# A change to a kernel

A Trainium2 kernel in raw Bass. Each change is traced through the code before it is run; then its result is given, and at the end why.

## The inputs

From the reference program:

~~~python
D_MODEL = 2048
BATCH = 1
SEQ = 256
DEPTH = 2
CHUNK = 64
EXPAND = 2
D_INNER = EXPAND * D_MODEL
HEAD_DIM = 128
N_HEADS = D_INNER // HEAD_DIM
N_LEFT_CHUNKS = 8
BAND = (N_LEFT_CHUNKS + 1) * CHUNK
REL_CLIP = 256
N_REL = 2 * REL_CLIP + 1
Q_BLOCK = 128
N_A_LAYERS = DEPTH // 2
N_B_LAYERS = DEPTH - N_A_LAYERS
EPS = 1e-6
NEG_INF = -1e30
N_META = 16
D_MIX = D_MODEL
CONV_W = D_MIX // 4
CONV_K = 31
HEAD_DIM_2 = 64
N_HEADS_2 = (D_MIX // 2) // HEAD_DIM_2
N_KV = 4
GROUP = N_HEADS_2 // N_KV
ATT_W = N_HEADS_2 * HEAD_DIM_2
KV_W = N_KV * HEAD_DIM_2
WINDOW = 128
BLOCK = 128
ROT_DIM = HEAD_DIM_2 // 4
ROPE_THETA = 500000.0
LRU_W = D_MIX // 4
LRU_HEADS = 8
LRU_HEAD_DIM = LRU_W // LRU_HEADS
LRU_CONV_K = 4
LRU_C = 8.0
IN_WIDTHS = (CONV_W, CONV_W, CONV_W,
             ATT_W, KV_W, KV_W, ATT_W,
             LRU_W, LRU_W)
IN_TOTAL = sum(IN_WIDTHS)
OUT_IN = CONV_W + ATT_W + LRU_W
LN_EPS = 1e-5
DEEPNORM_ALPHA = (2.0 * DEPTH) ** 0.25
NEG_INF_2 = -1e30
def setup_inputs(seed=0):
    out = dict(first_inputs(seed))
    for name, value in second_inputs(seed + 1).items():
        if name != "x":
            out[name + "_2"] = value
    return out
def setup_inputs(seed=0):
    import zlib
    import numpy as np
    out = dict(_drawn_inputs(seed))
    spreads = {}
    factors = {'a_norm': 8.0,
     'a_rel_bias': 8.0,
     'kv_norm': 8.0,
     'f_w': 2.912,
     'b_norm': 8.0,
     'final_norm': 2.888,
     'ln_in_g_2': 2.863,
     'conv_dw_b_2': 8.0,
     'conv_ln_g_2': 52.633,
     'conv_ln_b_2': 52.553,
     'conv_pw_b_2': 38.531,
     'attn_sinks_2': 48.367,
     'lru_conv_b_2': 8.0,
     'lru_ba_2': 200.0,
     'lru_bx_2': 64.0,
     'ln_in_b_2': 4.008}
    for name, (base, spread) in spreads.items():
        noise = np.random.default_rng([zlib.crc32(name.encode()), seed]).standard_normal(out[name].shape)
        drawn = base * np.exp(spread * noise) if base else spread * noise
        out[name] = __import__('jax').numpy.asarray(drawn.astype(out[name].dtype))
    for name, factor in factors.items():
        out[name] = (out[name] * factor).astype(out[name].dtype)
    return out
~~~

## The kernel

This version passes the check below. Parts that the changes do not touch are left out, as marked.

~~~python
from contextlib import ExitStack
import concourse.bass as bass
from concourse import mybir
import numpy as np
F32 = mybir.dt.float32
F32R = mybir.dt.float32r
ALU = mybir.AluOpType
ACT = mybir.ActivationFunctionType
AX_X = mybir.AxisListType.X
P = 128
D = 2048
KT = D // P
S = 256
META = 16
T = S + META
INNER = 4096
HEADS = INNER // P
PAIRS = HEADS // 2
UNIT_N = 256
PIECES = 4
PK = KT // PIECES
QKVG = 4
OUT_N = D // UNIT_N
EPS = 1e-6
LN_EPS = 1e-5
NEG = -1e30
SCALE = float(P) ** -0.5
CHUNK = 64
REL = 513
UNITS_ATT = QKVG * PAIRS
UNITS_OUT = 2 * OUT_N
UNIT0 = {"A": 0, "B": UNITS_ATT + UNITS_OUT}
OUTPUT0 = {"A": 0, "B": UNITS_ATT + OUT_N}
DEPTH = 2
HD = 64
HEADS_2 = 16
PAIRS_2 = HEADS_2 // 2
KV_HEADS = 4
ROT = 16
TAPS = 31
TAPS_PADDED = 33
CT = 4
COL = {"val": 0, "glu": 512, "c_gate": 1024, "q": 1536, "k": 2560, "v": 2816, "a_gate": 3072, "r_x": 4096,
# ... lines 44 to 46 left out
LAYER_VECTORS = ["ln_post_g", "ln_post_b", "conv_dw_b", "conv_ln_g", "conv_ln_b", "conv_pw_b", "lru_conv_b", "lru_ba",
                 "lru_bx", "lru_lambda", "lru_conv_w"]
VEC = {"ln_post_g": 0, "ln_post_b": 16, "conv_dw_b": 32, "conv_ln_g": 36, "conv_ln_b": 40, "conv_pw_b": 44,
       "lru_conv_b": 48, "lru_ba": 52, "lru_bx": 56, "lru_lambda": 60, "lru_conv_w": 64}
VEC_ROWS = 80
CONV_ROWS = TAPS * CT
CONV_D = CT * P
ALPHA = (2.0 * DEPTH) ** 0.25
LRU_C = 8.0
# ... lines 56 to 101 left out
    def __init__(self, tensor):
        self.tensor, self.at = tensor, 0
    def take(self, *shape):
        n = int(np.prod(shape))
        flat = self.tensor[:, self.at:self.at + n]
        self.at += n
        assert self.at <= self.tensor.shape[1], self.at
        if len(shape) == 1:
            return flat
        names = "abc"[:len(shape)]
        sizes = {x: s for x, s in zip(names, shape)}
        return flat.rearrange(f"p ({' '.join(names)}) -> p {' '.join(names)}", **sizes)
class Steps:
    def __init__(self, engine, sem):
        self.engine, self.sem, self.base, self.done = engine, sem, 0, 0
    def start(self, base):
        self.base, self.done = base, 0
    def __call__(self, instruction):
        instruction.then_inc(self.sem, 1)
        self.done += 1
        self.engine.wait_ge(self.sem, self.base + self.done)
VECTORS = ["a_norm", "b_norm", "kv_norm", "final_norm", "ln_in_g_2", "ln_in_b_2"]
def build_program(nc, io, const_at):
    with ExitStack() as ctx:
        def sb(name, shape, dt=F32):
            return ctx.enter_context(nc.sbuf_tensor(name, shape, dt))
        def sem(name):
            return ctx.enter_context(nc.semaphore(name))
# ... lines 130 to 138 left out
        proj = ctx.enter_context(nc.psum_tensor("proj", [P, 4, 512], F32))
        ps_s = ctx.enter_context(nc.psum_tensor("ps_s", [P, 2, 512], F32))
        ps_t = ctx.enter_context(nc.psum_tensor("ps_t", [P, 2, 512], F32))
        cum_dram = nc.dram_tensor("cumulative_log_forget", (HEADS, S), F32).ap()
        ident, ones = consts[:, 0:P], consts[:, P:2 * P]
        x1 = x_res[:, :, META:T]
        h_q = operand[:, 0:KT * 512].rearrange("p (k n) -> p k n", n=512)
        h_kv = operand[:, KT * 512:2 * KT * 512].rearrange("p (k n) -> p k n", n=512)
        gated = operand[:, 0:2 * KT * 512].rearrange("p (k n) -> p k n", n=512)
# ... lines 148 to 169 left out
        before = p_t.rearrange("p a b -> p (a b)")
# ... lines 171 to 253 left out
        h_split = sem("h_split")
# ... lines 255 to 280 left out
        og_done = sem("og_done")
        og_hi = sem("og_hi")
        og_split = sem("og_split")
# ... lines 284 to 355 left out
        copied_out_dve = sem("copied_out_dve")
        w_of = {
            "A": [io["a_w_in"][0][:, c * INNER:(c + 1) * INNER] for c in range(QKVG)],
            "B": [io["b_w_in"][0][:, 0:INNER], io["kv_w"][:, 0:INNER], io["kv_w"][:, INNER:2 * INNER],
                  io["b_w_in"][0][:, INNER:2 * INNER]],
# ... lines 361 to 363 left out
        def gain(vector, k):
            column = VECTORS.index(vector) * KT + k
            return gains[:, column:column + 1]
        pair0 = {"A": 0, "B": PAIRS}
        block = ctx.enter_context(nc.Block())
        @block.sync
        def _(sp):
            def load_unit(unit, w, row0, column):
                for s in range(PIECES):
                    sp.wait_ge(pieces_split, unit * PIECES + s + 1)
                    rows = w[row0 + s * PK * P:row0 + (s + 1) * PK * P, :]
                    src = rows.rearrange("(k p) n -> p k n", p=P)[:, :, bass.ds(column, UNIT_N)]
                    sp.dma_start(w_raw[:, s], src).then_inc(raw_landed[s], 16)
            sp.dma_start(x_in, io["x"][0].rearrange("(t p) n -> p t n", p=P)).then_inc(x_landed, 16)
            load_unit(0, w_of["A"][0], 0, 0)
            c = io["shape_constants"]
            for dst, name in ((consts[:, 0:P], "ident"), (consts[:, P:2 * P], "ones"), (tri, "tri"),
                              (masks["A"], "mask_a"), (masks["B"], "mask_b")):
                at, n = const_at[name]
                sp.dma_start(dst, c[:, at:at + n]).then_inc(consts_in, 16)
            for v, name in enumerate(VECTORS):
                src = io[name]
                src = src[0] if len(src.shape) == 2 else src
                sp.dma_start(vec_rows[v * KT:(v + 1) * KT, :],
                             src.rearrange("(k p) -> k p", p=P)).then_inc(consts_in, 16)
            sp.dma_start(fw, io["f_w"].rearrange("(k p) n -> p k n", p=P)).then_inc(consts_in, 16)
            for t in range(2):
                sp.dma_start(fb[:, t, :], io["f_b"].rearrange("(a n) -> a n", a=1).to_broadcast([P, HEADS]))\
                  .then_inc(consts_in, 16)
            def load_pair(phase, i, last):
                unit = UNIT0[phase] + QKVG * i
                n = pair0[phase] + i
                sp.wait_ge(bias_ready, n + 1)
                if phase == "A":
                    rb = io["a_rel_bias"]
                    src = bass.AP(rb.tensor, rb.offset + 2 * i * REL + (REL - 2 * S + P), [[1, P], [REL, 2], [1, S]])
                else:
                    src = bass.AP(cum_dram.tensor, 2 * i * S, [[0, P], [S, 2], [1, S]])
                sp.dma_start(bias_raw, src).then_inc(bias_landed, 16)
                for c in (1, 2, 3):
                    load_unit(unit + c, w_of[phase][c], 0, i * UNIT_N)
                if not last:
                    load_unit(unit + QKVG, w_of[phase][0], 0, (i + 1) * UNIT_N)
            for phase in phases:
                if phase == "B":
                    load_unit(UNIT0[phase], w_of[phase][0], 0, 0)
                    sp.wait_ge(cum_copied, 1)
                    sp.dma_start(cum_dram, cum_row).then_inc(cum_stored, 16)
                    sp.wait_ge(cum_stored, 16)
                with sp.Fori(0, PAIRS - 1) as i:
                    load_pair(phase, i, False)
                load_pair(phase, PAIRS - 1, True)
                with sp.Fori(0, OUT_N) as j:
                    for half in range(2):
                        load_unit(UNIT0[phase] + UNITS_ATT + 2 * j + half, w_out_of[phase], half * D, j * UNIT_N)
            sp.wait_ge(og_split, 16)
            sp.dma_start(meta_in, io["meta_tokens_2"]).then_inc(meta_landed, 16)
            load_unit(UNIT_2, io["w_in_2"][0], 0, COL["val"])
            sp.wait_ge(x_normed, 2)
            for dst, name in ((mask_2, "mask_2"), (cos, "cos"), (sin, "sin"), (perm, "perm"),
                              (spread.rearrange("p a b -> p (a b)"), "spread")):
                at, n = const_at[name]
                sp.dma_start(dst, io["shape_constants"][:, at:at + n]).then_inc(consts_2_in, 16)
            w_in = io["w_in_2"].rearrange("l d n -> (l d) n")
            w_out = io["w_out_2"].rearrange("l d n -> (l d) n")
            def load_rows(unit, w, row0, column):
                for s in range(PIECES):
                    sp.wait_ge(pieces_split, unit * PIECES + s + 1)
                    rows = w[bass.ds(row0 + s * PK * P, PK * P), :]
                    src = rows.rearrange("(k p) n -> p k n", p=P)[:, :, bass.ds(column, UNIT_N)]
                    sp.dma_start(w_raw[:, s], src).then_inc(raw_landed[s], 16)
            with sp.Fori(0, DEPTH) as l:
# ... lines 436 to 444 left out
                for j in (1, 2, 3):
                    load_rows(u0 + j, w_in, l * D, UNIT_N * j)
                load_rows(u0 + U_K, w_in, l * D, COL["k"])
                load_rows(u0 + U_V, w_in, l * D, COL["v"])
                for first, column, count in ((U_Q, COL["q"], 4), (U_RX, COL["r_x"], 2), (U_CGATE, COL["c_gate"], 2),
                                             (U_AGATE, COL["a_gate"], 4), (U_RGATE, COL["r_gate"], 2)):
                    with sp.Fori(0, count) as j:
                        load_rows(u0 + first + j, w_in, l * D, column + j * UNIT_N)
                u = u0 + U_SMALL
                for s in range(2):
                    sp.wait_ge(pieces_split, u * PIECES + s + 1)
                    src = io["conv_pw_w_2"][bass.ds(l, 1)].rearrange("a (k p) n -> p (a k) n", p=P)
                    sp.dma_start(w_raw[:, s], src[:, :, s * UNIT_N:(s + 1) * UNIT_N]).then_inc(raw_landed[s], 16)
                for s in range(2, 4):
                    sp.wait_ge(pieces_split, u * PIECES + s + 1)
                    src = io["lru_blocks"][bass.ds(l, 1)].rearrange("a p t n -> p (a t) n")
                    sp.dma_start(w_raw[:, s, 0:2], src[:, 2 * s - 4:2 * s - 2, :]).then_inc(raw_landed[s], 16)
                with sp.Fori(0, OUT_N) as j:
                    load_rows(u0 + U_OUT + j, w_out, l * D, j * UNIT_N)
                load_rows(u0 + UNITS_2, w_in, l * -D + (DEPTH - 1) * D, COL["val"])
            for c in range(4):
                for t in range(2):
                    sp.wait_ge(copied_out_dve if t == 0 else copied_out_act, c + 1)
                    sp.dma_start(io["out"][0, t * P:(t + 1) * P, c * 512:(c + 1) * 512],
                                 out_rows[:, t, c * 512:(c + 1) * 512]).then_inc(out_stored, 16)
# ... lines 470 to 509 left out
            def affine_half(n, g, b):
                for c in range(4):
                    pool.wait_ge(ln_scaled, 4 * n + c + 1)
                    rows = slice(4 * c + 2, 4 * c + 4)
                    over_rows = [a[:, rows].unsqueeze(2).to_broadcast([P, 2, T]) for a in (g, b)]
                    pool.tensor_tensor(x_res[:, rows, :], x_res[:, rows, :], over_rows[0], ALU.mult).then_inc(affine_scaled, 1)
                    pool.wait_ge(affine_scaled, 4 * n + c + 1)
                    pool.tensor_tensor(x_res[:, rows, :], x_res[:, rows, :], over_rows[1], ALU.add).then_inc(affine_pool, 1)
# ... lines 518 to 541 left out
                def tap_of(column):
                    return vec[:, column:column + CT].unsqueeze(2).to_broadcast([P, CT, T])
# ... lines 544 to 556 left out
        def _(act):
            act.sem_inc(s_added, 1)
            act.sem_inc(o_2_taken, 1)
            def split_hi(unit, s):
                piece = unit * PIECES + s
                act.wait_ge(raw_landed[s], 16 * unit + 16)
                act.wait_ge(pieces_used, piece + 1)
                act.activation(w_hi[:, s], w_raw[:, s], ACT.Copy).then_inc(hi_ready, 1)
            def copy_half(last_unit, output, bank, scale=1.0):
                act.wait_ge(pieces_used, PIECES * (last_unit + 2))
                act.wait_ge(proj_free, output + 2)
                act.activation(part, proj[:, 2 * bank:2 * bank + 2, S:512], ACT.Copy, scale=scale)\
                   .then_inc(half_copied, 1)
            def root_of(n):
                act.wait_ge(mean_ready, n + 1)
                act.activation(root, part[:, 0, :], ACT.Sqrt).then_inc(root_ready, 1)
            def h_his(r, vector, dst):
                for c in range(4):
                    act.wait_ge((normed_dve, normed_pool)[c % 2], 2 * r + c // 2 + 1)
                    for k in range(4 * c, 4 * c + 4):
                        m = act.activation(dst[:, k, 0:S], y_norm[:, k, :], ACT.Identity, scale=gain(vector, k))
                    m.then_inc(h_hi, 1)
            act.wait_ge(consts_in, 16 * (5 + len(VECTORS) + 3))
            act.activation(fw_hi[:], fw, ACT.Copy).then_inc(fw_hi_ready, 1)
            for s in range(PIECES):
                split_hi(0, s)
            for j in range(KT // 2):
                act.wait_ge(x_copied, j + 1)
                if j >= 1:
                    act.wait_ge(sumsq_ready, j)
                act.activation(squares, x1[:, 2 * j:2 * j + 2, :], ACT.Square).then_inc(squared, 1)
            def pair(phase, i, last):
                n = pair0[phase] + i
                unit = UNIT0[phase] + QKVG * i
                output = OUTPUT0[phase] + QKVG * i
                for s in range(PIECES):
                    split_hi(unit + 2, s)
                copy_half(unit + 1, output + 1, 1)
                for s in range(PIECES):
                    split_hi(unit + 3, s)
                copy_half(unit + 2, output + 2, 0)
                split_hi(unit + 4, 0)
                split_hi(unit + 4, 1)
                act.wait_ge(negmax_ready, n + 1)
                for h in range(2):
                    for t, (a, b) in enumerate(((0, P), (P, 384))):
                        act.activation(scores[:, h, a:b], scores[:, h, a:b], ACT.Exp, bias=row_max[:, t, h:h + 1],
                                       accum_out=row_sum[:, t, h:h + 1]).then_inc(exp_done, 1)
                split_hi(unit + 4, 2)
                split_hi(unit + 4, 3)
                copy_half(unit + 3, output + 3, 1, scale=0.5)
                act.wait_ge(turned, n + 1)
                act.activation(p_t, ps_t[:, :, 0:384], ACT.Copy).then_inc(pt_ready, 1)
                act.wait_ge(proj_free, output + 3 + 3)
                act.activation(tanh_g, g_t, ACT.Tanh).then_inc(tanh_done, 1)
                if not last:
                    for s in range(PIECES):
                        split_hi(unit + 5, s)
                    copy_half(unit + 4, output + 4, 0, scale=SCALE)
            def gated_hi(phase, c):
                act.activation(gated[:, 4 * c:4 * c + 4, 0:S], og[:, 4 * c:4 * c + 4, :], ACT.Copy).then_inc(og_hi, 1)
            for phase in phases:
                r = phases.index(phase)
                root_of(r)
                if phase == "A":
                    act.wait_ge(vec_copied, 1)
                    h_his(r, "a_norm", h_q)
                else:
                    h_his(r, "b_norm", h_q)
                    h_his(r, "kv_norm", h_kv)
                    act.wait_ge(gate_exp_in, 1)
                    act.activation(gate_t, gate_u, ACT.Exp, scale=-1.0).then_inc(gate_exp, 1)
                for s in range(PIECES):
                    split_hi(UNIT0[phase] + 1, s)
                copy_half(UNIT0[phase], OUTPUT0[phase], 0, scale=SCALE)
                with act.Fori(0, PAIRS - 1) as i:
                    pair(phase, i, False)
                pair(phase, PAIRS - 1, True)
                unit = UNIT0[phase] + UNITS_ATT
                og0 = pair0[phase]
                for c in range(4):
                    act.wait_ge(og_done, og0 + 2 * c + 3)
                    gated_hi(phase, c)
                    split_hi(unit + 1, c)
                act.wait_ge(og_done, og0 + PAIRS + 1)
                for c in range(4, 8):
                    gated_hi(phase, c)
                    split_hi(unit + 2, c - 4)
                def out_update(phase, j, bank):
                    unit = UNIT0[phase] + UNITS_ATT + 2 * j
                    output = OUTPUT0[phase] + UNITS_ATT + j
                    copy_half(unit + 1, output, bank)
                    act.wait_ge(x_updated, 8 * phases.index(phase) + j + 1)
                    act.activation(squares, x1[:, bass.ds(2 * j, 2), :], ACT.Square).then_inc(squared, 1)
                out_update(phase, 0, 0)
                with act.Fori(0, (OUT_N - 2) // 2) as m:
                    for jj in range(2):
                        j = 2 * m + 1 + jj
                        u = unit + 2 * j
                        for half in range(2):
                            for s in range(PIECES):
                                split_hi(u + 1 + half, s)
                        out_update(phase, j, (1 + jj) % 2)
                j = OUT_N - 1
                u = unit + 2 * j
                for half in range(2):
                    for s in range(PIECES):
                        split_hi(u + 1 + half, s)
                out_update(phase, j, 1)
            root_of(2)
# ... lines 667 to 682 left out
            layer_norm(0, g, b)
            def copy_output(unit, output, bank, dst, scale=1.0):
                act.wait_ge(pieces_used, PIECES * (unit + 2))
                act.wait_ge(proj_free, output + 2)
                act.activation(dst, proj[:, 2 * bank:2 * bank + 2, 0:T], ACT.Copy, scale=scale).then_inc(proj_free, 1)
            def hi_of(dst, src):
                act.activation(dst, src, ACT.Copy).then_inc(y_hi_ready, 1)
            with act.Fori(0, DEPTH) as l:
# ... lines 691 to 698 left out
                for j in range(4):
                    for s in range(PIECES):
                        split_hi(u0 + j + 1, s)
                    copy_output(u0 + j, o0 + j, j % 2, slots[:, 2 * j:2 * j + 2, :], 0.5)
                act.wait_ge(proj_free, o0 + 4 + 2)
                act.activation(tanh_2, slots[:, 4:8, :], ACT.Tanh).then_inc(glu_tanh, 1)
                act.wait_ge(conv_in, l + 1)
                for j in range(4, 10):
                    for s in range(PIECES):
                        split_hi(u0 + j + 1, s)
                    dst = k_raw if j == U_K else v_raw if j == U_V else slots[:, 8 + 2 * (j - U_Q):10 + 2 * (j - U_Q), :]
                    copy_output(u0 + j, o0 + j, j % 2, dst)
                def exponentials(n):
                    act.wait_ge(neg_max_ready, n + 1)
                    for h in range(2):
                        act.activation(s2[:, h, 0:145], s2[:, h, 0:145], ACT.Exp, bias=neg_max[:, 0, h:h + 1],
                                       accum_out=sums_2[:, 0, h:h + 1])
                        act.activation(s2[:, h, 145:418], s2[:, h, 145:418], ACT.Exp, bias=neg_max[:, 1, h:h + 1],
                                       accum_out=sums_2[:, 1, h:h + 1])
                        m = act.activation(sm[0:META, h, :], sm[0:META, h, :], ACT.Exp, bias=neg_max[0:META, 2, h:h + 1],
                                           accum_out=sums_2[0:META, 2, h:h + 1])
                    m.then_inc(exp_2_done, 1)
# ... lines 721 to 741 left out
                def gate_tanhs(count, src):
                    if count:
                        act.wait_ge(gate_used, 5 * l + count)
                    act.activation(tanh_2, src, ACT.Tanh).then_inc(gate_tanh, 1)
# ... lines 746 to 824 left out
        def _(pe):
            pe.sem_inc(pieces_used, PIECES)
            pe.sem_inc(o_2_done, 1)
            def multiply(unit, bank, rhs, first=True, last=True, chunk_wait=None):
                for s in range(PIECES):
                    pe.wait_ge(pieces_split, unit * PIECES + s + 1 + PIECES)
                    if chunk_wait is not None:
                        chunk_wait(s)
                    for kk in range(PK):
                        k = s * PK + kk
                        for t in range(2):
                            cols = slice(t * P, (t + 1) * P)
                            end = k == KT - 1
                            pe.matmul(proj[:, 2 * bank + t, :], w_hi[:, s, kk, cols], rhs[:, k, :],
                                      start=first and k == 0, stop=False)
                            m = pe.matmul(proj[:, 2 * bank + t, 0:S], w_lo[:, s, kk, cols], rhs[:, k, 0:S],
                                          start=False, stop=last and end)
                    m.then_inc(pieces_used, 1)
            def norm_sum(n, ready):
                pe.wait_ge(sumsq_ready, ready)
                pe.matmul(ps_t[:, 0, 0:S], ones, sumsq[:, 0, :], start=True, stop=False)
                pe.matmul(ps_t[:, 0, 0:S], ones, sumsq[:, 1, :], start=False, stop=True).then_inc(norm_summed, 1)
            pe.wait_ge(consts_in, 16 * (5 + len(VECTORS) + 3))
            pe.transpose(ps_s[:, 0, 0:len(VECTORS) * KT], vec_rows[0:len(VECTORS) * KT, :],
                         ident[0:len(VECTORS) * KT, 0:len(VECTORS) * KT]).then_inc(vec_turned, 1)
            pe.wait_ge(x_landed, 16)
            for j in range(KT // 2):
# ... lines 852 to 858 left out
                m.then_inc(x_turned, 1)
            def pair(phase, i, last):
                n = pair0[phase] + i
                unit = UNIT0[phase] + QKVG * i
                output = OUTPUT0[phase] + QKVG * i
                other = h_q if phase == "A" else h_kv
                pe.wait_ge(proj_free, output + 2)
                multiply(unit + 1, 1, other)
                pe.wait_ge(proj_free, output + 3)
                multiply(unit + 2, 0, other)
                pe.wait_ge(proj_free, output + 4)
                pe.wait_ge(og_done, n + 1)
                for h in range(2):
                    pe.matmul(ps_s[:, h, 0:P], q_t[:, h, 0:P], k_t[:, h, 0:P], start=True, stop=True)
                    m = pe.matmul(ps_s[:, h, P:384], q_t[:, h, P:S], k_t[:, h, :], start=True, stop=True)
                m.then_inc(scores_done, 1)
                multiply(unit + 3, 1, h_q)
                pe.wait_ge(proj_free, output + 5)
                pe.wait_ge(p_ready, n + 1)
                for h in range(2):
                    for c in range(3):
                        pe.transpose(ps_t[:, h, c * P:(c + 1) * P], scores[:, h, (0, P, 2 * P)[c]:(0, P, 2 * P)[c] + P], ident)
                    for t in range(2):
                        m = pe.transpose(ps_s[:, h, t * P:(t + 1) * P], v_t[:, h, t * P:(t + 1) * P], ident)
                m.then_inc(turned, 1)
                if not last:
                    pe.wait_ge(proj_free, output + 5)
                    multiply(unit + 4, 0, h_q)
                    values(n)
            def values(n):
                pe.wait_ge(pt_ready, n + 1)
                pe.wait_ge(v_tok_ready, n + 1)
                for h in range(2):
                    pe.matmul(ps_s[:, h, 0:S], v_tok[:, h, 0:P], p_t[:, h, 0:S], start=True, stop=False)
                    m = pe.matmul(ps_s[:, h, P:S], v_tok[:, h, P:S], p_t[:, h, S:384], start=False, stop=True)
                m.then_inc(o_done, 1)
            def gates():
                pe.wait_ge(fw_split, 1)
                for t in range(2):
                    for k in range(KT):
                        hi = h_kv[:, k, t * P:(t + 1) * P]
                        lo = h_kv[:, k, S + t * P:S + (t + 1) * P]
                        pe.matmul(ps_t[:, 0, t * HEADS:(t + 1) * HEADS], hi, fw_hi[:, k, :], start=k == 0, stop=False)
                        pe.matmul(ps_t[:, 0, t * HEADS:(t + 1) * HEADS], hi, fw_lo[:, k, :], start=False, stop=False)
                        m = pe.matmul(ps_t[:, 0, t * HEADS:(t + 1) * HEADS], lo, fw_hi[:, k, :], start=False, stop=k == KT - 1)
                m.then_inc(z_done, 1)
                pe.wait_ge(logf_ready, 1)
                pe.matmul(ps_s[:, 0, 0:HEADS], tri, gate[:, 0, :], start=True, stop=True)
                pe.matmul(ps_s[:, 0, HEADS:2 * HEADS], ones, gate[:, 0, :], start=True, stop=False)
                pe.matmul(ps_s[:, 0, HEADS:2 * HEADS], tri, gate[:, 1, :], start=False, stop=True)
                pe.matmul(ps_s[0:HEADS, 1, 0:P], gate[:, 0, :], tri, start=True, stop=True)
                pe.matmul(ps_s[0:HEADS, 1, P:S], gate[:, 0, :], ones, start=True, stop=False)
                pe.matmul(ps_s[0:HEADS, 1, P:S], gate[:, 1, :], tri, start=False, stop=True).then_inc(cum_done, 1)
            for phase in phases:
                r = phases.index(phase)
                norm_sum(r, 8 * (r + 1))
                h0 = 0 if phase == "A" else 4
                pe.wait_ge(proj_free, OUTPUT0[phase] + 1)
                multiply(UNIT0[phase], 0, h_q, chunk_wait=lambda s: pe.wait_ge(h_split, h0 + s + 1))
                if phase == "B":
                    pe.wait_ge(h_split, 12)
                    gates()
                with pe.Fori(0, PAIRS - 1) as i:
                    pair(phase, i, False)
                pair(phase, PAIRS - 1, True)
                def halves(j, bank, peeled=False):
                    unit = UNIT0[phase] + UNITS_ATT + 2 * j
                    pe.wait_ge(proj_free, OUTPUT0[phase] + UNITS_ATT + j + 1)
                    wait = (lambda s: pe.wait_ge(og_split, 8 * r + s + 1)) if peeled else None
                    multiply(unit, bank, gated[:, 0:KT], last=False, chunk_wait=wait)
                    if peeled:
                        values(pair0[phase] + PAIRS - 1)
                    wait = (lambda s: pe.wait_ge(og_split, 8 * r + 4 + s + 1)) if peeled else None
                    multiply(unit + 1, bank, gated[:, KT:2 * KT], first=False, chunk_wait=wait)
                halves(0, 0, peeled=True)
                with pe.Fori(0, (OUT_N - 2) // 2) as m:
                    for jj in range(2):
                        halves(2 * m + 1 + jj, (1 + jj) % 2)
                halves(OUT_N - 1, 1)
            norm_sum(2, 24)
            pe.wait_ge(meta_landed, 16)
            for k in range(KT):
                m = pe.transpose(ps_s[:, 0, k * META:(k + 1) * META], meta_in[:, k * P:(k + 1) * P], ident[0:META, 0:META])
            m.then_inc(meta_turned, 1)
            def layer_norm_sums(n, summable):
                pe.wait_ge(ln_summable, summable)
                pe.matmul(ps_t[:, 0, 0:T], ones, ln_sums[:, 0, :], start=True, stop=False)
                pe.matmul(ps_t[:, 0, 0:T], ones, ln_sums[:, 1, :], start=False, stop=True).then_inc(ln_summed, 1)
                for c in range(4):
                    pe.wait_ge(ln_squared, 4 * n + c + 1)
                    for k in range(4):
                        m = pe.matmul(ps_t[:, 1, 0:T], ones, ln_sq[c % 2][:, k, :], start=c + k == 0, stop=c + k == 6)
                    m.then_inc(ln_sq_used, 1)
            layer_norm_sums(0, 1)
            def products(bank, t, s, kk, cols, hi, lo, first, last):
                out = proj[:, 2 * bank + t, 0:T]
                pe.matmul(out, w_hi[:, s, kk, cols], hi, start=first, stop=False)
                pe.matmul(out, w_hi[:, s, kk, cols], lo, start=False, stop=False)
                return pe.matmul(out, w_lo[:, s, kk, cols], hi, start=False, stop=last)
            def multiply_piece(unit, bank, s, hi, lo, chunk_wait=None):
                pe.wait_ge(pieces_split, unit * PIECES + s + 1 + PIECES)
                if chunk_wait is not None:
                    chunk_wait(s)
                for kk in range(PK):
                    k = s * PK + kk
                    for t in range(2):
                        m = products(bank, t, s, kk, slice(t * P, (t + 1) * P), hi[:, k, :], lo[:, k, :], k == 0, k == KT - 1)
                m.then_inc(pieces_used, 1)
            def multiply_2(unit, output, bank, hi, lo, chunk_wait=None):
                pe.wait_ge(proj_free, output + 1)
                for s in range(PIECES):
                    multiply_piece(unit, bank, s, hi, lo, chunk_wait)
            with pe.Fori(0, DEPTH) as l:
                u0 = UNIT_2 + UNITS_2 * l
# ... lines 973 to 977 left out
                for j in range(U_K):
                    wait = (lambda s: pe.wait_ge(in_split, 4 * l + s + 1)) if j == 0 else None
                    multiply_2(u0 + j, o0 + j, j % 2, in_hi, in_lo, wait)
                multiply_2(u0 + U_K, o0 + U_K, 0, in_hi, in_lo)
                multiply_2(u0 + U_V, o0 + U_V, 1, in_hi, in_lo)
                pe.wait_ge(consts_2_in, 16 * 5)
                for r in range(2):
                    if r == 0:
                        pe.wait_ge(proj_free, o0 + U_K + 3)
                    else:
                        pe.wait_ge(k_spread_ready, KV_HEADS * l + 2)
                    for e, banks in ((0, ps_s), (1, ps_t)):
# ... lines 990 to 1003 left out
                def turn_probabilities(n):
                    pe.wait_ge(p_2_ready, n + 1)
                    pe.wait_ge(o_2_taken, n + 1)
                    for h in range(2):
                        pe.transpose(ps_t[:, h, 0:P], s2[:, h, META:144], ident)
                        pe.transpose(ps_t[:, h, P:2 * P], s2[:, h, 162:290], ident)
                        pe.transpose(ps_t[:, h, 2 * P:3 * P], s2[:, h, 290:418], ident)
                        pe.transpose(ps_s[0:META, h, 0:META], sm[0:META, h, 0:META], ident[0:META, 0:META])
                        pe.transpose(ps_s[0:META, h, META:144], s2[:, h, 0:META], ident)
                        m = pe.transpose(ps_s[0:META, h, 144:T], s2[:, h, 146:162], ident)
                    m.then_inc(turned_2, 1)
                def head_values(n):
                    pe.wait_ge(pt2_ready, n + 1)
                    pe.wait_ge(ptm_ready, n + 1)
                    for h in range(2):
                        out = ps_t[HD * h:HD * h + HD, 0, :]
                        pe.matmul(out[:, 0:T], v_now[0:META, 0, :], ptm[0:META, h, :], start=True, stop=False)
                        pe.matmul(out[:, META:T], v_now[:, 1, :], pt2[:, h, 0:2 * P], start=False, stop=False)
                        m = pe.matmul(out[:, META + P:T], v_now[:, 2, :], pt2[:, h, 2 * P:3 * P], start=False, stop=True)
                    m.then_inc(o_2_done, 1)
# ... lines 1024 to 1082 left out
                splits = (5, 5, 5, 6)
                multiply_2(u0 + U_OUT, o0 + O_OUT, 0, y_hi, y_lo, lambda s: pe.wait_ge(y_split, 6 * l + splits[s]))
                with pe.Fori(0, (OUT_N - 2) // 2) as m3:
                    for jj in range(2):
# ... lines 1087 to 1090 left out
            for c in range(4):
                pe.wait_ge(affine_act, 4 * DEPTH + c + 1)
                pe.wait_ge(affine_pool, 4 * DEPTH + c + 1)
                for t in range(2):
                    bank = (2 * c + t) % 4
                    if c >= 2:
                        pe.wait_ge(copied_out_dve if t == 0 else copied_out_act, c - 1)
                    for kk in range(4):
                        m = pe.transpose(proj[:, bank, kk * P:(kk + 1) * P],
# ... lines 1100 to 1102 left out
        def _(dve):
# ... lines 1104 to 1107 left out
            dve.sem_inc(bias_ready, 1)
            def split_lo(unit, s):
                dve.wait_ge(hi_ready, unit * PIECES + s + 1)
                dve.tensor_tensor(w_lo[:, s], w_raw[:, s], w_hi[:, s].bitcast(F32), ALU.subtract).then_inc(pieces_split, 1)
            def take_output(output, bank, dst, scale=1.0):
                dve.wait_ge(half_copied, output + 1)
                dve.scalar_tensor_tensor(dst, proj[:, 2 * bank:2 * bank + 2, 0:S], scale, part, ALU.mult, ALU.add)\
                   .then_inc(proj_free, 1)
            def refine(rstd, mean, spare):
                step(dve.tensor_tensor(spare, mean, rstd, ALU.mult))
                step(dve.scalar_tensor_tensor(spare, spare, -0.5, rstd, ALU.mult, ALU.mult))
                return dve.scalar_tensor_tensor(rstd, spare, 1.5, rstd, ALU.add, ALU.mult)
            def reciprocal_root(n):
                dve.wait_ge(norm_summed, n + 1)
                dve.tensor_scalar(part[:, 0, :], ps_t[:, 0, 0:S], 1.0 / D, EPS, ALU.mult, ALU.add).then_inc(mean_ready, 1)
                dve.wait_ge(root_ready, n + 1)
                step(dve.reciprocal(rstd, root))
                refine(rstd, part[:, 0, :], part[:, 1, :]).then_inc(rstd_ready, 1)
                dve.wait_ge(rstd_ready, n + 1)
            def normed():
                for c in (0, 2):
                    dve.tensor_tensor(y_norm[:, 4 * c:4 * c + 4, :], x1[:, 4 * c:4 * c + 4, :],
                                      rstd.unsqueeze(1).to_broadcast([P, 4, S]), ALU.mult).then_inc(normed_dve, 1)
            def h_los(count, vector, dst):
                for c in range(4):
                    dve.wait_ge(h_hi, 4 * count + c + 1)
                    for k in range(4 * c, 4 * c + 4):
                        m = dve.scalar_tensor_tensor(dst[:, k, S:512], y_norm[:, k, :], gain(vector, k),
                                                     dst[:, k, 0:S].bitcast(F32), ALU.mult, ALU.subtract)
                    m.then_inc(h_split, 1)
            dve.memset(eps[:, 0:1], EPS).then_inc(dve_step, 1)
            dve.memset(eps[:, 1:2], LN_EPS).then_inc(dve_step, 1)
# ... lines 1140 to 1160 left out
            dve.tensor_tensor(sumsq, sumsq, squares, ALU.add).then_inc(sumsq_ready, 1)
            def pair(phase, i, last):
                n = pair0[phase] + i
                unit = UNIT0[phase] + QKVG * i
                output = OUTPUT0[phase] + QKVG * i
                for s in range(PIECES):
                    split_lo(unit + 2, s)
                take_output(output + 1, 1, k_t)
                for s in range(PIECES):
                    split_lo(unit + 3, s)
                take_output(output + 2, 0, v_t)
                dve.wait_ge(scores_done, n + 1)
                dve.wait_ge(bias_ready, n + 2)
                dve.tensor_tensor(scores, ps_s[:, :, 0:384], bias, ALU.add).then_inc(s_added, 1)
                split_lo(unit + 4, 0)
                dve.wait_ge(s_added, n + 2)
                dve.tensor_reduce(row_max[:, 0, :], scores[:, :, 0:P], AX_X, ALU.max)
                dve.tensor_reduce(row_max[:, 1, :], scores[:, :, P:384], AX_X, ALU.max).then_inc(maxed, 1)
                dve.wait_ge(maxed, n + 1)
                dve.tensor_scalar(row_max, row_max, -1.0, None, ALU.mult).then_inc(negmax_ready, 1)
                split_lo(unit + 4, 1)
                dve.wait_ge(exp_done, 4 * n + 4)
                dve.reciprocal(row_sum, row_sum).then_inc(recip_ready, 1)
                dve.wait_ge(recip_ready, n + 1)
                for h in range(2):
                    for t, (a, b) in enumerate(((0, P), (P, 384))):
                        m = dve.tensor_scalar(scores[:, h, a:b], scores[:, h, a:b], row_sum[:, t, h:h + 1], None, ALU.mult)
                m.then_inc(p_ready, 1)
                split_lo(unit + 4, 2)
                split_lo(unit + 4, 3)
                take_output(output + 3, 1, g_t, scale=0.5)
                dve.wait_ge(turned, n + 1)
                dve.tensor_copy(v_tok, ps_s[:, :, 0:S]).then_inc(v_tok_ready, 1)
                if not last:
                    split_lo(unit + 5, 0)
                dve.wait_ge(tanh_done, n + 1)
                dve.scalar_tensor_tensor(tanh_g, tanh_g, 1.0, g_t, ALU.add, ALU.mult).then_inc(silu_ready, 1)
                if not last:
                    for s in range(1, PIECES):
                        split_lo(unit + 5, s)
                    take_output(output + 4, 0, q_t, scale=SCALE)
                    gate_heads(n, 2 * i)
            def gate_heads(n, head):
                dve.wait_ge(o_done, n + 1)
                dve.wait_ge(silu_ready, n + 1)
                dve.tensor_tensor(og[:, bass.ds(head, 2), :], ps_s[:, :, 0:S], tanh_g, ALU.mult).then_inc(og_done, 1)
            def forget_gates():
                dve.wait_ge(z_done, 1)
                step(dve.tensor_tensor(gate, ps_t[:, 0, 0:2 * HEADS].rearrange("p (t h) -> p t h", t=2), fb, ALU.add))
                dve.scalar_tensor_tensor(gate_u, gate, -1.0, gate, ALU.mult, ALU.max).then_inc(gate_exp_in, 1)
                step(dve.tensor_scalar(gate, gate, 0.0, None, ALU.min))
                dve.wait_ge(gate_exp, 1)
                step(dve.tensor_scalar(gate_u, gate_t, 2.0, None, ALU.add))
                step(dve.reciprocal(gate_u, gate_u))
                step(dve.tensor_tensor(gate_t, gate_t, gate_u, ALU.mult))
                step(dve.tensor_tensor(gate_u, gate_t, gate_t, ALU.mult))
                step(dve.tensor_scalar(cum, gate_u, 1.0 / 19, None, ALU.mult))
                for c in range(8, 0, -1):
                    step(dve.scalar_tensor_tensor(cum, cum, 1.0 / (2 * c + 1), gate_u, ALU.add, ALU.mult))
                step(dve.scalar_tensor_tensor(cum, cum, 1.0, gate_t, ALU.add, ALU.mult))
                dve.scalar_tensor_tensor(gate, cum, -2.0, gate, ALU.mult, ALU.add).then_inc(logf_ready, 1)
                dve.wait_ge(cum_done, 1)
                dve.tensor_copy(cum, ps_s[:, 0, 0:2 * HEADS].rearrange("p (t h) -> p t h", t=2))
                dve.tensor_scalar(cum_row, ps_s[0:HEADS, 1, 0:S], -1.0, None, ALU.mult).then_inc(cum_copied, 1)
            for phase in phases:
                r = phases.index(phase)
                reciprocal_root(r)
                normed()
                if phase == "A":
                    h_los(0, "a_norm", h_q)
                else:
                    h_los(1, "b_norm", h_q)
                    h_los(2, "kv_norm", h_kv)
                    forget_gates()
                for s in range(PIECES):
                    split_lo(UNIT0[phase] + 1, s)
                take_output(OUTPUT0[phase], 0, q_t, scale=SCALE)
                with dve.Fori(0, PAIRS - 1) as i:
                    pair(phase, i, False)
                pair(phase, PAIRS - 1, True)
                unit = UNIT0[phase] + UNITS_ATT
                def gated_lo(c):
                    dve.wait_ge(og_hi, 8 * r + c + 1)
                    chunk = slice(4 * c, 4 * c + 4)
                    dve.tensor_tensor(gated[:, chunk, S:512], og[:, chunk, :], gated[:, chunk, 0:S].bitcast(F32), ALU.subtract)\
                       .then_inc(og_split, 1)
                for c in range(4):
                    gated_lo(c)
                    split_lo(unit + 1, c)
                gate_heads(pair0[phase] + PAIRS - 1, 2 * (PAIRS - 1))
                for c in range(4, 8):
                    gated_lo(c)
                    split_lo(unit + 2, c - 4)
                def out_update(j, bank):
                    output = OUTPUT0[phase] + UNITS_ATT + j
                    take_output(output, bank, v_t)
                    dve.wait_ge(proj_free, output + 3)
                    xs = x1[:, bass.ds(2 * j, 2), :]
                    dve.tensor_tensor(xs, xs, v_t, ALU.add).then_inc(x_updated, 1)
                    dve.wait_ge(squared, 8 * (r + 1) + j + 1)
                    dve.tensor_tensor(sumsq, sumsq, squares, ALU.add).then_inc(sumsq_ready, 1)
                step(dve.memset(sumsq, 0.0))
                out_update(0, 0)
                with dve.Fori(0, (OUT_N - 2) // 2) as m:
                    for jj in range(2):
                        j = 2 * m + 1 + jj
                        u = unit + 2 * j
                        for half in range(2):
                            for s in range(PIECES):
                                split_lo(u + 1 + half, s)
                        out_update(j, (1 + jj) % 2)
                j = OUT_N - 1
                u = unit + 2 * j
                for half in range(2):
                    for s in range(PIECES):
                        split_lo(u + 1 + half, s)
                out_update(j, 1)
            reciprocal_root(2)
# ... lines 1279 to 1290 left out
            def over(row, n):
                return row.unsqueeze(1).to_broadcast([P, n, T])
# ... lines 1293 to 1307 left out
            LAYER_STEPS = 32
            def half_piece_lo(unit, s):
                dve.wait_ge(hi_ready, unit * PIECES + s + 1)
                dve.tensor_tensor(w_lo[:, s, 0:2], w_raw[:, s, 0:2], w_hi[:, s, 0:2].bitcast(F32), ALU.subtract)\
                   .then_inc(pieces_split, 1)
            def lo_of(count, chunk, src):
                dve.wait_ge(y_hi_ready, 6 * l + count)
                rows = slice(4 * chunk, 4 * chunk + 4)
                return dve.tensor_tensor(y_lo[:, rows, :], src, y_hi[:, rows, :].bitcast(F32), ALU.subtract)\
                          .then_inc(y_split, 1)
            def silu_of(count, dst, half):
                dve.wait_ge(gate_tanh, 5 * l + count)
                dve.scalar_tensor_tensor(dst, tanh_2, 1.0, half, ALU.add, ALU.mult).then_inc(gate_used, 1)
                dve.wait_ge(gate_used, 5 * l + count)
            with dve.Fori(0, DEPTH) as l:
# ... lines 1323 to 1350 left out
                dve.tensor_scalar(lru_c8[:, 0, :], small[:, 3, :], LRU_C, None, ALU.mult)
                dve.tensor_scalar(lru_c8[:, 1, :], small[:, 3, :], -LRU_C, None, ALU.mult).then_inc(lru_c_ready, 1)
                for j in range(4):
                    for s in range(PIECES):
# ... lines 1355 to 1382 left out
                def tap_group(count, j):
                    dve.wait_ge(conv_tap, TAPS_PADDED * l + count)
                    for t in range(CT):
                        m = dve.scalar_tensor_tensor(conv[:, t, :].unsqueeze(1), c_pad[:, t:t + 1, bass.ds(j, T)],
                                                     taps[:, bass.ds(CT * j + t, 1)], conv[:, t, :].unsqueeze(1), ALU.mult, ALU.add)
                    m.then_inc(conv_tap, 1)
# ... lines 1389 to 1485 left out
                lo_of(6, 3, lru_t)
                def mixed(j, bank):
                    unit = u0 + U_OUT + j
                    output = o0 + O_OUT + j
                    dve.wait_ge(pieces_used, PIECES * (unit + 2))
                    dve.wait_ge(proj_free, output + 2)
                    xs = x_res[:, bass.ds(2 * j, 2), :]
                    dve.scalar_tensor_tensor(xs, xs, ALPHA, proj[:, 2 * bank:2 * bank + 2, 0:T], ALU.mult, ALU.add)\
                       .then_inc(proj_free, 1)
                    dve.wait_ge(proj_free, output + 3)
                    dve.wait_ge(ln_summable, OUT_N * l + j + 1)
                    dve.tensor_tensor(ln_sums, ln_sums, xs, ALU.add).then_inc(ln_summable, 1)
# ... lines 1498 to 1508 left out
NAMES = ["x", "a_norm", "a_w_in", "a_rel_bias", "a_w_out", "kv_norm", "kv_w", "f_w", "f_b", "b_norm", "b_w_in",
# ... lines 1510 to 1524 left out
def kernel(**inputs):
# ... lines 1526 to 1531 left out
    io = {name: nc.dram_tensor(f"in_{name}_dram", a.shape, mybir.dt.from_np(a.dtype), kind="ExternalInput").ap()
          for name, a in arrays.items()}
    io["out"] = nc.dram_tensor("out_dram", (1, S, D), F32, kind="ExternalOutput").ap()
# ... lines 1535 to 1538 left out
~~~

## The check

Each version is built for the chip and then run in the instruction-level simulator with its race detector on. The run must end, and the outputs must be finite and agree with the reference within bounds. A version can fail by a data race, a semaphore race, a deadlock, NaN or inf, wrong values, a read of memory that it has not written, or a refusal by the build. The simulator fills memory that was never written with NaN and refuses most reads of bytes that still belong to an earlier tile. The race detector takes semaphore waits and drains, with what follows from them, as order. Queue order serves between TensorE's matmuls and transposes, except in the row-tile case below; on another engine it does not order a compute instruction's write after an earlier compute instruction's read, whatever the distance. It also counts as data races, when nothing orders them, two engines on one PSUM bank and 32-partition quadrant, reads included; two matmuls from different row tiles of one tiling mode into one bank and quadrant; and two Pool instructions in which different Q7 cores both read or both write the same 16 partitions, the cores being counted from each operand's start partition. A wait on an engine's compute instruction covers its earlier compute instructions. Most reads of SBUF or PSUM bytes last written under another tensor's name are refused, padding included.

## Change 1, to the kernel above

~~~diff
--- before.py
+++ after.py
@@ -400,13 +400,17 @@
                 else:
                     src = bass.AP(cum_dram.tensor, 2 * i * S, [[0, P], [S, 2], [1, S]])
                 sp.dma_start(bias_raw, src).then_inc(bias_landed, 16)
-                for c in (1, 2, 3):
+                for c in (2, 3):
                     load_unit(unit + c, w_of[phase][c], 0, i * UNIT_N)
                 if not last:
-                    load_unit(unit + QKVG, w_of[phase][0], 0, (i + 1) * UNIT_N)
+                    for c in (0, 1):
+                        load_unit(unit + QKVG + c, w_of[phase][c], 0, (i + 1) * UNIT_N)
             for phase in phases:
-                if phase == "B":
-                    load_unit(UNIT0[phase], w_of[phase][0], 0, 0)
+                if phase == "A":
+                    load_unit(1, w_of[phase][1], 0, 0)
+                else:
+                    for c in (0, 1):
+                        load_unit(UNIT0[phase] + c, w_of[phase][c], 0, 0)
                     sp.wait_ge(cum_copied, 1)
                     sp.dma_start(cum_dram, cum_row).then_inc(cum_stored, 16)
                     sp.wait_ge(cum_stored, 16)
@@ -613,7 +617,8 @@
                     for s in range(PIECES):
                         split_hi(unit + 5, s)
                     copy_half(unit + 4, output + 4, 0, scale=SCALE)
-            def gated_hi(phase, c):
+            def gated_hi(og0, c):
+                act.wait_ge(og_done, og0 + 2 * c + 3)
                 act.activation(gated[:, 4 * c:4 * c + 4, 0:S], og[:, 4 * c:4 * c + 4, :], ACT.Copy).then_inc(og_hi, 1)
             for phase in phases:
                 r = phases.index(phase)
@@ -622,8 +627,8 @@
                     act.wait_ge(vec_copied, 1)
                     h_his(r, "a_norm", h_q)
                 else:
+                    h_his(r, "kv_norm", h_kv)
                     h_his(r, "b_norm", h_q)
-                    h_his(r, "kv_norm", h_kv)
                     act.wait_ge(gate_exp_in, 1)
                     act.activation(gate_t, gate_u, ACT.Exp, scale=-1.0).then_inc(gate_exp, 1)
                 for s in range(PIECES):
@@ -634,14 +639,11 @@
                 pair(phase, PAIRS - 1, True)
                 unit = UNIT0[phase] + UNITS_ATT
                 og0 = pair0[phase]
-                for c in range(4):
-                    act.wait_ge(og_done, og0 + 2 * c + 3)
-                    gated_hi(phase, c)
-                    split_hi(unit + 1, c)
-                act.wait_ge(og_done, og0 + PAIRS + 1)
-                for c in range(4, 8):
-                    gated_hi(phase, c)
-                    split_hi(unit + 2, c - 4)
+                gated_hi(og0, 0)
+                for c in range(8):
+                    if c < 7:
+                        gated_hi(og0, c + 1)
+                    split_hi(unit + 1 + c // 4, c % 4)
                 def out_update(phase, j, bank):
                     unit = UNIT0[phase] + UNITS_ATT + 2 * j
                     output = OUTPUT0[phase] + UNITS_ATT + j
@@ -902,6 +904,7 @@
                         pe.matmul(ps_t[:, 0, t * HEADS:(t + 1) * HEADS], hi, fw_lo[:, k, :], start=False, stop=False)
                         m = pe.matmul(ps_t[:, 0, t * HEADS:(t + 1) * HEADS], lo, fw_hi[:, k, :], start=False, stop=k == KT - 1)
                 m.then_inc(z_done, 1)
+            def running_sums():
                 pe.wait_ge(logf_ready, 1)
                 pe.matmul(ps_s[:, 0, 0:HEADS], tri, gate[:, 0, :], start=True, stop=True)
                 pe.matmul(ps_s[:, 0, HEADS:2 * HEADS], ones, gate[:, 0, :], start=True, stop=False)
@@ -912,22 +915,25 @@
             for phase in phases:
                 r = phases.index(phase)
                 norm_sum(r, 8 * (r + 1))
-                h0 = 0 if phase == "A" else 4
+                if phase == "B":
+                    pe.wait_ge(h_split, 8)
+                    gates()
+                h0 = 0 if phase == "A" else 8
                 pe.wait_ge(proj_free, OUTPUT0[phase] + 1)
                 multiply(UNIT0[phase], 0, h_q, chunk_wait=lambda s: pe.wait_ge(h_split, h0 + s + 1))
                 if phase == "B":
-                    pe.wait_ge(h_split, 12)
-                    gates()
+                    running_sums()
                 with pe.Fori(0, PAIRS - 1) as i:
                     pair(phase, i, False)
                 pair(phase, PAIRS - 1, True)
                 def halves(j, bank, peeled=False):
                     unit = UNIT0[phase] + UNITS_ATT + 2 * j
                     pe.wait_ge(proj_free, OUTPUT0[phase] + UNITS_ATT + j + 1)
-                    wait = (lambda s: pe.wait_ge(og_split, 8 * r + s + 1)) if peeled else None
-                    multiply(unit, bank, gated[:, 0:KT], last=False, chunk_wait=wait)
-                    if peeled:
-                        values(pair0[phase] + PAIRS - 1)
+                    def first_wait(s):
+                        if s == 1:
+                            values(pair0[phase] + PAIRS - 1)
+                        pe.wait_ge(og_split, 8 * r + s + 1)
+                    multiply(unit, bank, gated[:, 0:KT], last=False, chunk_wait=first_wait if peeled else None)
                     wait = (lambda s: pe.wait_ge(og_split, 8 * r + 4 + s + 1)) if peeled else None
                     multiply(unit + 1, bank, gated[:, KT:2 * KT], first=False, chunk_wait=wait)
                 halves(0, 0, peeled=True)
@@ -1219,6 +1225,7 @@
                     step(dve.scalar_tensor_tensor(cum, cum, 1.0 / (2 * c + 1), gate_u, ALU.add, ALU.mult))
                 step(dve.scalar_tensor_tensor(cum, cum, 1.0, gate_t, ALU.add, ALU.mult))
                 dve.scalar_tensor_tensor(gate, cum, -2.0, gate, ALU.mult, ALU.add).then_inc(logf_ready, 1)
+            def copy_sums():
                 dve.wait_ge(cum_done, 1)
                 dve.tensor_copy(cum, ps_s[:, 0, 0:2 * HEADS].rearrange("p (t h) -> p t h", t=2))
                 dve.tensor_scalar(cum_row, ps_s[0:HEADS, 1, 0:S], -1.0, None, ALU.mult).then_inc(cum_copied, 1)
@@ -1229,11 +1236,13 @@
                 if phase == "A":
                     h_los(0, "a_norm", h_q)
                 else:
-                    h_los(1, "b_norm", h_q)
-                    h_los(2, "kv_norm", h_kv)
+                    h_los(1, "kv_norm", h_kv)
+                    h_los(2, "b_norm", h_q)
                     forget_gates()
                 for s in range(PIECES):
                     split_lo(UNIT0[phase] + 1, s)
+                if phase == "B":
+                    copy_sums()
                 take_output(OUTPUT0[phase], 0, q_t, scale=SCALE)
                 with dve.Fori(0, PAIRS - 1) as i:
                     pair(phase, i, False)
@@ -1244,13 +1253,13 @@
                     chunk = slice(4 * c, 4 * c + 4)
                     dve.tensor_tensor(gated[:, chunk, S:512], og[:, chunk, :], gated[:, chunk, 0:S].bitcast(F32), ALU.subtract)\
                        .then_inc(og_split, 1)
-                for c in range(4):
-                    gated_lo(c)
-                    split_lo(unit + 1, c)
+                gated_lo(0)
+                gated_lo(1)
                 gate_heads(pair0[phase] + PAIRS - 1, 2 * (PAIRS - 1))
-                for c in range(4, 8):
-                    gated_lo(c)
-                    split_lo(unit + 2, c - 4)
+                for c in range(8):
+                    if 1 <= c < 7:
+                        gated_lo(c + 1)
+                    split_lo(unit + 1 + c // 4, c % 4)
                 def out_update(j, bank):
                     output = OUTPUT0[phase] + UNITS_ATT + j
                     take_output(output, bank, v_t)
~~~

### Trace

**Step 1. Hunks in order.**
1. SP, `load_pair`: loads of units c=2,3, then units +4 and +5 of the next pair. A preamble loads unit 1 (phase A) or units 0 and 1 (phase B, before `cum_copied`). Touches `w_raw`, `raw_landed`, `pieces_split`, the bias DMA.
2. ACT, `gated_hi`: takes `og0` and carries the `og_done` wait inside.
3. ACT, phase B: `kv_norm` is split before `b_norm`; `h_hi` counts 5..12.
4. ACT, end of attention: `gated_hi` runs one chunk ahead of `split_hi`.
5. PE: `gates` is cut; the tail becomes `running_sums` (`ps_s`, `cum_done`).
6. PE, phase B: `gates` before unit 0, `h0 = 8`, `running_sums` after. In `halves`, `values` moves inside the first half at s == 1.
7. DVE: `copy_sums` is cut out of `forget_gates`.
8. DVE, phase B: kv before b; `copy_sums` after the split of unit 1.
9. DVE, end of attention: `gated_lo(0)`, `gated_lo(1)`, `gate_heads`, then the interleave.

**Step 2. Is every unit still loaded once, in order?** Phase A: unit 0 early, unit 1 in the preamble. Trip i=0 has unit=0 and loads 2, 3, 4, 5. Trip 7 has unit=28: 30, 31, 32, 33, the last two at column 8*256. Trip 14 has unit=56: 58, 59, 60, 61. The last pair loads 62, 63. Output units follow from 64 to 79, and phase B starts at 80, 81. Each `w_of[phase][c]` matches its unit. `raw_landed[s]` still reaches 16*unit+16 with unit, and each load waits `unit * PIECES + s + 1`, the split of the previous unit's same piece. The sequence is unchanged.

**Step 3. Can the moved bias DMA or the `cum_copied` wait block SP?** In phase A unit 1 waits only for unit 0's splits, and the constants that ACT waits for are issued before it. `load_pair(n)` waits `bias_ready` n+1. Unit +5 waits for the split of unit +4, which DVE does during pair n, whose bias DMA has already been issued. DVE then splits unit +5 at the end of that pair.

In phase B unit 80 was split by the last `u + 1 + half` of the A output loop (64+14+2 = 80), although its raw load comes at the head of phase B. That load waits for splits of unit 79, which precede it. Unit 81 then waits for splits of 80. ACT and DVE reach `split_hi(80)` and `split_lo(80)` before the last A update, as before. No wait here points forward.

**Step 4. Phase B, is the gate chain circular?** ACT: kv his, b his, `gate_exp_in`, Exp, splits of 81, `copy_half`. DVE: `h_los(1, "kv_norm")`, `h_los(2, "b_norm")`, `forget_gates`, `split_lo` of 81, `copy_sums`, `take_output`. PE: `h_split` 8, `gates`, unit 80 at `h_split` 9..12, `running_sums`.

`z_done` needs only `h_split` 8 and `fw_split`. `gate_exp` needs `gate_exp_in`, and ACT's two `h_his` need only the norms. Unit 80's multiply needs `h_split` 12, which DVE reaches before waiting for `z_done`. Splits of 81 need `raw_landed` for 81 (SP issues it before `cum_copied`) and `pieces_used` of 80. `running_sums` needs `logf_ready`, which precedes the split of 81 on DVE. `cum_done` then frees `copy_sums`, and SP stores. The chain runs to its end.

**Step 5. Do the swapped counts name the right data?** A left `h_split` and `h_hi` at 4. `h_los(1)` waits `h_hi` 5..8, now ACT's kv writes to `h_kv`; `h_los(2)` waits 9..12 for `h_q`. So `h_split` 8 covers all of `h_kv`, hi and lo, for `gates`, and `h0 + s + 1` = 9..12 covers `h_q` in chunks of four k. Later pairs in phase B read `h_kv` after that. These counts agree.

**Step 6. PSUM in phase B.** `gates` writes `ps_t[:, 0, ...]`, where `norm_sum` left sums that DVE read in `reciprocal_root`; `h_split` 8 comes later on DVE. Group t=1's `start` clears bits over t=0, which is complete by then. The Trainium skill's PSUM page says only bits are cleared, not data.

`running_sums` writes `ps_s`; `gate_heads` of the A tail read it long before `logf_ready`. The next writer of `ps_s` is pair 0's scores, after `proj_free >= output + 4`. With two banks free at the start, that count is the release of output+1, which DVE issues after `copy_sums`. The write in `copy_sums` to `cum` follows the read at `logf_ready` through PE's `cum_done`. Closed.

**Step 7. What ran only after `cum_stored` before?** Loads of 81 used to follow the store. Now DVE's write of `q_t` can overlap the DMA reading `cum_row`, and ACT's `copy_half` write to `part` can overlap DVE's gate arithmetic. `k_t` cannot: it follows the split of 82, loaded after `cum_stored`. Whether `cum_row`, `gate`, `gate_u`, `gate_t` or `cum` shares bytes with `q_t` or `part` is in left-out layout lines. By the printed names they are separate, so no conflict follows, but a risk stays.

**Step 8. Do the `og_done` waits cover each chunk?** PE's `og_done >= n + 1` before scores n implies one initial count, so pair p complete gives p+2. Chunk c holds heads 4c..4c+3, pairs 2c and 2c+1, hence og0+2c+3. For c=7 that is og0+17, the old PAIRS+1. For c=4 it is og0+11, earlier than before but right. `gated` overlays `h_q` and `h_kv`: ACT's `copy_half(unit + 3)` waited for `pieces_used` of the pair's last multiply, so PE's reads are over, and DVE inherits this through `half_copied`.

**Step 9. Does the tail deadlock?** Let u be the first output unit.
- ACT: hi0, hi1, split(u+1,0), hi2, split(u+1,1), hi3, split(u+1,2), hi4, split(u+1,3), hi5, split(u+2,0), hi6, split(u+2,1), hi7, split(u+2,2), split(u+2,3).
- DVE: lo0, lo1, `gate_heads`, split(u+1,0), lo2, split(u+1,1), lo3, and so on; lo7 precedes split(u+2,2).

PE piece 0 needs lo0. At s=1 PE runs `values(last)`, which needs `pt_ready` and `v_tok_ready`, both from the pair. So `o_done` arrives and `gate_heads` proceeds. Piece 1 needs lo1, already issued. split(u+1,0) needs piece 0 only.

Middle: piece 3 needs lo3, after split(u+1,1), which needs piece 1. Then u+1 piece 0 needs lo4, after split(u+1,2), which needs piece 2. Last: u+1 piece 3 needs lo7, after split(u+2,1), which needs u+1 piece 1; hi7 needs only `gate_heads`. ACT's final split needs u+1 piece 3. Every dependency points backward.

**Step 10. `values` inside an open accumulation.** `proj` banks of the first half stay open while `values` writes `ps_s`, other banks, so its `start=True` clears nothing in `proj`. `ps_s` was read by the `v_tok` copy, covered by `v_tok_ready`. `og` heads 30 and 31 are written before `og_done` og0+17, ahead of hi7. SP's `og_split >= 16` still follows both `gate_heads` and lo7.

**Step 11. Weighing.** Counts, chunk order and bank use all close; no semaphore gained a second incrementing engine. The riskiest new access is `copy_sums` behind the split of unit 81, closed by loading `UNIT0[phase] + c` ahead of `sp.wait_ge(cum_copied, 1)`. What is left is possible sharing of bytes in the unprinted layout, which would show as a data race. The forecast is a pass.

Verdict before the run: it passes the check (chance of passing: 83 in 100).

### Result

The version passed the check.

## Why change 1 passed

A near version deadlocked:

~~~text
DeadlockException: Deadlock detected!
simulate(): machine quiescent with 44 timeline(s) still parked — deadlock:
  core 0 I-1287: parked on SemWait { wait: SyncWait { sync_type: semaphore, id: 133, ant_name: Some("cum_copied"), wait_mode: sem_ge_imm, wait_value: Some(1), wait_reg: None }, receive_overhead_ns: 8 }
  core 0 I-2061: parked on SemWait { wait: SyncWait { sync_type: semaphore, id: 100, ant_name: Some("raw_landed_0"), wait_mode: sem_ge_imm, wait_value: Some(1312), wait_reg: None }, receive_overhead_ns: 4 }
[cut]
~~~

From that version to this one:

~~~diff
--- before.py
+++ after.py
@@ -401,11 +401,15 @@
                     src = bass.AP(cum_dram.tensor, 2 * i * S, [[0, P], [S, 2], [1, S]])
                 sp.dma_start(bias_raw, src).then_inc(bias_landed, 16)
-                for c in (1, 2, 3):
+                for c in (2, 3):
                     load_unit(unit + c, w_of[phase][c], 0, i * UNIT_N)
                 if not last:
-                    load_unit(unit + QKVG, w_of[phase][0], 0, (i + 1) * UNIT_N)
+                    for c in (0, 1):
+                        load_unit(unit + QKVG + c, w_of[phase][c], 0, (i + 1) * UNIT_N)
             for phase in phases:
-                if phase == "B":
-                    load_unit(UNIT0[phase], w_of[phase][0], 0, 0)
+                if phase == "A":
+                    load_unit(1, w_of[phase][1], 0, 0)
+                else:
+                    for c in (0, 1):
+                        load_unit(UNIT0[phase] + c, w_of[phase][c], 0, 0)
                     sp.wait_ge(cum_copied, 1)
                     sp.dma_start(cum_dram, cum_row).then_inc(cum_stored, 16)
~~~

The easiest break is the head of phase B. `copy_sums()` now stands after `split_lo(UNIT0[phase] + 1, s)`, so `cum_copied` depends on unit 81 having been loaded. SP stays clear of a cycle because `load_unit(UNIT0[phase] + c, w_of[phase][c], 0, 0)` runs for c = 0 and 1 before `sp.wait_ge(cum_copied, 1)`.

The near version loaded only unit 80 there and left unit 81 to `load_pair`, behind that wait. Its message shows one instruction parked on `cum_copied` at 1 and another on `raw_landed_0` at 1312. `split_hi` waits for `16 * unit + 16`, and 16 * 81 + 16 = 1312, so ACT likely is the second. SP waits for DVE's copy, DVE for ACT's `hi_ready` of unit 81, and ACT for SP's load: a closed ring. The deciding rule comes from the code: each queue runs in order, and a wait must not stand ahead of the load its own release needs.

In the kernel before the change, the copy stood inside `forget_gates`, ahead of the split of unit 81, so the late load was harmless. The attention tail also holds: `values` at s == 1 lets `gate_heads` finish before DVE splits the next unit.

On a chip. No chip run of this version is shown, and a pass in the simulator leaves that open.

The trace in hindsight. The forecast was right. Step 4 decided it: it noted that SP issues unit 81 before `cum_copied` and that `copy_sums` follows the split of 81; step 11 names the line. The 1312 in the near run confirms that dependency. Recounted: trips 0, 7 and 14 load 2 to 5, 30 to 33 and 58 to 61; `og0+17` equals the old `og0 + PAIRS + 1`; the tail order of steps 9 and 10 holds. Step 7 rested on left-out layout lines: whether `cum_row`, `gate_t` or others share bytes with `q_t` or `part`. The result settles that doubt for the check: no race was reported. Step 6's two free banks at the start were inferred from the waits, as was step 8's initial count.

To carry over. When a result copy is moved behind another piece of work on one engine, check that the loader which waits for that copy has already issued the load that this work needs.
